# A change to a kernel

A Trainium2 kernel in Tile. Each change is traced through the code before it is run; then its result is given, and at the end why.

## The inputs

From the reference program:

~~~python
D_MODEL = 1024
BATCH = 1
SEQ = 512
DEPTH = 2
N_A_LAYERS = DEPTH // 2
N_B_LAYERS = DEPTH - N_A_LAYERS
D_FF = 256 * ((8 * D_MODEL // 3 + 255) // 256)
CONV_WIDTH = 3
HEAD_DIM = 64
N_HEADS = D_MODEL // (2 * HEAD_DIM)
Q_BLOCK = 128
EPS = 1e-6
LAMBDA_STD = 0.1
kernel_name = "yoco_shortconv_diffattn_macaron"
_drawn_inputs = setup_inputs
def setup_inputs(seed: int = 0) -> dict:
    key = jax.random.key(seed)
    ks = jax.random.split(key, 20)
    f32 = jnp.float32
    nrm = lambda k, shape, fan_in: jax.random.normal(k, shape, f32) * (fan_in ** -0.5)
    return {
        "x": jax.random.normal(ks[0], (BATCH, SEQ, D_MODEL), f32),
        "g_norm": 1.0 + 0.02 * jax.random.normal(ks[1], (DEPTH, 6, D_MODEL), f32),
        "w_ffn_gate": nrm(ks[2], (DEPTH, 2, D_MODEL, D_FF), D_MODEL),
        "w_ffn_up": nrm(ks[3], (DEPTH, 2, D_MODEL, D_FF), D_MODEL),
        "w_ffn_down": nrm(ks[4], (DEPTH, 2, D_FF, D_MODEL), D_FF),
        "w_conv_in": nrm(ks[5], (N_A_LAYERS, D_MODEL, 3 * D_MODEL), D_MODEL),
        "w_conv": nrm(ks[6], (N_A_LAYERS, CONV_WIDTH, D_MODEL), CONV_WIDTH),
        "w_conv_out": nrm(ks[7], (N_A_LAYERS, D_MODEL, D_MODEL), D_MODEL),
        "g_kv": 1.0 + 0.02 * jax.random.normal(ks[8], (D_MODEL,), f32),
        "w_kv": nrm(ks[9], (D_MODEL, 2 * D_MODEL), D_MODEL),
        "w_q": nrm(ks[10], (N_B_LAYERS, D_MODEL, D_MODEL), D_MODEL),
        "lambda_q1": LAMBDA_STD * jax.random.normal(ks[11], (N_B_LAYERS, HEAD_DIM), f32),
        "lambda_k1": LAMBDA_STD * jax.random.normal(ks[12], (N_B_LAYERS, HEAD_DIM), f32),
        "lambda_q2": LAMBDA_STD * jax.random.normal(ks[13], (N_B_LAYERS, HEAD_DIM), f32),
        "lambda_k2": LAMBDA_STD * jax.random.normal(ks[14], (N_B_LAYERS, HEAD_DIM), f32),
        "g_subln": 1.0 + 0.02 * jax.random.normal(ks[15], (N_B_LAYERS, 2 * HEAD_DIM), f32),
        "w_o": nrm(ks[16], (N_B_LAYERS, D_MODEL, D_MODEL), D_MODEL),
    }
def setup_inputs(seed=0):
    import zlib
    import numpy as np
    out = dict(_drawn_inputs(seed))
    spreads = {}
    factors = {'g_kv': 3.571, 'lambda_k2': 2.741, 'g_subln': 5.225}
    for name, (base, spread) in spreads.items():
        noise = np.random.default_rng([zlib.crc32(name.encode()), seed]).standard_normal(out[name].shape)
        drawn = base * np.exp(spread * noise) if base else spread * noise
        out[name] = __import__('jax').numpy.asarray(drawn.astype(out[name].dtype))
    for name, factor in factors.items():
        out[name] = (out[name] * factor).astype(out[name].dtype)
    return out
~~~

## The kernel

This version passes the check below.

~~~python
import math
from contextlib import ExitStack
import concourse.bass as bass
import concourse.tile as tile
from concourse import mybir
from concourse.masks import make_identity
from concourse._compat import with_exitstack
F32 = mybir.dt.float32
F32R = mybir.dt.float32r
BF16 = mybir.dt.bfloat16
AF = mybir.ActivationFunctionType
ALU = mybir.AluOpType
AX = mybir.AxisListType
PSUM = bass.MemoryType.PSUM
P = 128
D = 1024
S = 512
FF = 2816
NK = D // P
NF = FF // P
NH = 8
HD = 64
EPS = 1e-6
CHUNKS = [(0, 7), (7, 14), (14, 22)]
HALVES = [(0, 256), (256, 512)]
FULL = (0, 512)
HEAD_PAIRS = 3
TAIL = 4
POST_FIRST = 4
WUNITS = 7
TEMPS = 4
HALF_TEMPS = 10
RAW = 2
LAMBDA_INIT = 0.8 - 0.6 * math.exp(-0.3 * 1)
MASKED = -3.0e38
@with_exitstack
def yoco_kernel(ctx: ExitStack, tc, i, out):
    nc = tc.nc
    const = ctx.enter_context(tc.tile_pool(name="const", bufs=1))
    xpool = ctx.enter_context(tc.tile_pool(name="xpool", bufs=1))
    apool = ctx.enter_context(tc.tile_pool(name="apool", bufs=5 * NK))
    mpool = ctx.enter_context(tc.tile_pool(name="mpool", bufs=1))
    wraw = ctx.enter_context(tc.tile_pool(name="wraw", bufs=RAW))
    wsp = ctx.enter_context(tc.tile_pool(name="wsp", bufs=WUNITS))
    tpool = ctx.enter_context(tc.tile_pool(name="tpool", bufs=1))
    small = ctx.enter_context(tc.tile_pool(name="small", bufs=4))
    rpool = ctx.enter_context(tc.tile_pool(name="rpool", bufs=1))
    def slot(dtype, name):
        return apool.tile([P, S], dtype, tag="a", name=name)
    def parts_of(name):
        return slot(F32R, name + "_hi"), slot(F32R, name + "_lo")
    def large(dtype, name):
        return mpool.tile([P, 4, 2 + S], dtype, tag="l", name=name, bufs=2)
    def temp(n=S, name="t"):
        if n <= S // 2:
            return tpool.tile([P, S // 2], F32, tag="th", name=name, bufs=HALF_TEMPS)[:, :n]
        return tpool.tile([P, S], F32, tag="t", name=name, bufs=TEMPS)[:, :n]
    ps = ctx.enter_context(tc.tile_pool(name="ps", bufs=6, space=PSUM))
    pst = ctx.enter_context(tc.tile_pool(name="pst", bufs=2, space=PSUM))
    nc.scalar.preload_act_table_set("abs_reciprocal_sqrt_and_small")
    halves = {}
    for n in (D, 2 * HD):
        halves[n] = const.tile([P, P], F32, name=f"half{n}")
        nc.vector.memset(halves[n], -0.5 / n)
    eps = const.tile([P, 1], F32, name="eps")
    nc.vector.memset(eps, EPS)
    gn = const.tile([P, 12, NK], F32, name="gn")
    nc.scalar.dma_start(gn, i["gn"])
    gkv = const.tile([P, NK], F32, name="gkv")
    nc.scalar.dma_start(gkv, i["gkv"])
    wcv = const.tile([P, NK, 3], F32, name="wcv")
    nc.scalar.dma_start(wcv, i["wcv"])
    gsub = const.tile([P, 1], F32, name="gsub")
    nc.scalar.dma_start(gsub, i["gsub"])
    x = xpool.tile([P, NK, S], F32, name="x")
    for k in range(0, NK, 2):
        nc.sync.dma_start(x[:, k : k + 2, :256], i["x"][:, k : k + 2, :256])
    half_g = const.tile([P, 12, NK], F32, name="half_g")
    nc.vector.tensor_scalar_mul(half_g, gn, 0.5)
    def pair_of_units(name):
        hi = wsp.tile([P, 1024], F32R, tag="whi", name=name + "hi")
        lo = wsp.tile([P, 1024], F32R, tag="wlo", name=name + "lo")
        return hi, lo
    def unit(src, n):
        raw = wraw.tile([P, 1024], F32, tag="raw", name="raw")
        nc.sync.dma_start(raw[:, :n], src)
        hi, lo = pair_of_units("w")
        nc.scalar.copy(hi[:, :n], raw[:, :n])
        nc.vector.tensor_tensor(lo[:, :n], raw[:, :n], hi.bitcast(F32)[:, :n], op=ALU.subtract)
        return hi, lo
    def split(dst_hi, dst_lo, src, on_act=True):
        if on_act:
            nc.scalar.copy(dst_hi, src)
        else:
            nc.vector.tensor_copy(dst_hi, src)
        nc.vector.tensor_tensor(dst_lo, src, dst_hi.bitcast(F32), op=ALU.subtract)
    def products(acc, pairs, first=True, last=True):
        n = len(pairs)
        for j, (wh, wl, ah, al) in enumerate(pairs):
            nc.tensor.matmul(acc, wh, ah, start=first and j == 0, stop=False)
            nc.tensor.matmul(acc, wh, al, start=False, stop=False)
            nc.tensor.matmul(acc, wl, ah, start=False, stop=last and j == n - 1)
    def cols(u, k):
        return u[0][:, k * P : (k + 1) * P], u[1][:, k * P : (k + 1) * P]
    def sums(us, t):
        return [ps.tile([P, S], F32, tag="ps", name="acc")[:, : t[1] - t[0]] for _ in us]
    def projects(us, h, t, accs=None, ks=None, nk=None):
        accs = accs or sums(us, t)
        for k in ks or range(len(h)):
            hh, hl = h[k]
            for u, acc in zip(us, accs):
                pair = cols(u, k) + (hh[:, t[0] : t[1]], hl[:, t[0] : t[1]])
                products(acc, [pair], k == 0, k == (nk or len(h)) - 1)
        return accs
    def project(u, h, t):
        return projects([u], h, t)[0]
    def inv_rms(total, dst, n, by_log=False):
        y = temp(n, "n_y")
        if by_log:
            nc.scalar.activation(y, total, AF.Ln, bias=eps, scale=-2.0)
            nc.scalar.activation(y, y, AF.Exp, scale=-0.5)
        else:
            nc.scalar.activation(y, total, AF.Abs_reciprocal_sqrt, bias=eps, scale=-2.0)
        q = temp(n, "n_q")
        nc.scalar.square(q, y)
        nc.vector.scalar_tensor_tensor(q, total, -0.5 * EPS, q, op0=ALU.add, op1=ALU.mult)
        nc.vector.scalar_tensor_tensor(dst, q, 1.5, y, op0=ALU.add, op1=ALU.mult)
    def squares_of(accs, src, m):
        acc = accs[m % 2]
        if m < 2:
            nc.scalar.square(acc, src)
        else:
            sq = temp(src.shape[-1], "sq")
            nc.scalar.square(sq, src)
            nc.vector.tensor_tensor(acc, acc, sq, op=ALU.add)
    def total_of(accs, n):
        tot = pst.tile([P, S], F32, tag="st", name="tot")[:, :n]
        for j, acc in enumerate(accs):
            nc.tensor.matmul(tot, halves[D], acc, start=j == 0, stop=j == 1)
        return tot
    def new_h():
        return [parts_of("h") for _ in range(NK)]
    class Prenorm:
        def __init__(self, gi):
            self.gi, self.h = gi, new_h()
            self.r2 = rpool.tile([P, S], F32, tag="r2", name="r2")
        def hi(self, k, t):
            a, b = t
            nc.scalar.mul(self.h[k][0][:, a:b], x[:, k, a:b], gn[:, self.gi, k : k + 1])
        def lo(self, k, t):
            a, b = t
            hh, hl = self.h[k]
            nc.vector.scalar_tensor_tensor(
                hl[:, a:b],
                x[:, k, a:b],
                gn[:, self.gi, k : k + 1],
                hh.bitcast(F32)[:, a:b],
                op0=ALU.mult,
                op1=ALU.subtract,
            )
        def rest(self, t):
            a, b = t
            accs = [rpool.tile([P, S // 2], F32, tag=z, name=z) for z in ("xacc0", "xacc1")]
            for k in range(NK):
                squares_of(accs, x[:, k, a:b], k)
            inv_rms(total_of(accs, b - a), self.r2[:, a:b], b - a)
    class Store:
        def hi(self, k, t):
            a, b = t
            nc.sync.dma_start(out[:, k, a:b], x[:, k, a:b])
        def lo(self, k, t):
            pass
        def rest(self, t):
            pass
    def post(f, r1, c, t, after, ks=range(NK)):
        a, b = t
        for k in ks:
            d = temp(b - a, "d")
            nc.vector.scalar_tensor_tensor(d, f[k][:, a:b], c[:, k : k + 1], r1, op0=ALU.mult, op1=ALU.mult)
            nc.vector.tensor_tensor(x[:, k, a:b], x[:, k, a:b], d, op=ALU.add)
            after.hi(k, t)
            if k > 0:
                after.lo(k - 1, t)
        if k == NK - 1:
            after.lo(k, t)
    def run(steps):
        for _ in steps:
            pass
    def closing(groups, c, after, then, step=2):
        f = [slot(F32, "f") if p is None else p for p in groups.parts]
        faccs = [rpool.tile([P, S], F32, tag=z, name=z) for z in ("facc0", "facc1")]
        def finish(ms, t):
            a, b = t
            for m, acc in zip(ms, groups(ms, t)):
                if groups.parts[m] is None:
                    nc.scalar.copy(f[m][:, a:b], acc)
                else:
                    nc.vector.tensor_tensor(f[m][:, a:b], f[m][:, a:b], acc, op=ALU.add)
                squares_of([z[:, a:b] for z in faccs], f[m][:, a:b], m)
        def rms(t):
            a, b = t
            for m in range(NK - TAIL, NK):
                finish([m], t)
            r1 = temp(b - a, "r1")
            inv_rms(total_of([z[:, a:b] for z in faccs], b - a), r1, b - a)
            return r1
        for m in range(0, NK - TAIL, step):
            finish(range(m, m + step), FULL)
        one, two = HALVES
        post(f, rms(one), c, one, after)
        r1 = rms(two)
        ahead = then(one)
        next(ahead, None)
        after.rest(one)
        post(f, r1, c, two, after, range(POST_FIRST))
        next(ahead, None)
        post(f, r1, c, two, after, range(POST_FIRST, NK))
        run(ahead)
        after.rest(two)
        run(then(two))
    class Groups:
        def __init__(self, load, a, parts=None):
            self.load, self.a, self.units, self.begun = load, a, {}, ()
            self.parts = parts or [None] * NK
        def __call__(self, ms, t):
            for m in ms:
                if m not in self.units:
                    self.units[m] = self.load(m)
            us = [self.units[m] for m in ms]
            if self.begun and list(ms) == [0]:
                return projects(us, self.a, t, *self.begun)
            return projects(us, self.a, t)
        def begin(self, ks):
            if not self.begun:
                self.units[0] = self.load(0)
                self.begun = sums([0], FULL), None
            projects([self.units[0]], self.a, FULL, self.begun[0], ks, NK)
            self.begun = self.begun[0], range(ks[-1] + 1, NK)
    def ffn(l, s, h, pn, extra=None):
        r2 = pn.r2
        parts = [None] * NK
        load = lambda m: (unit(i["wg"][l, s, m], 1024), unit(i["wu"][l, s, m], 1024))
        us, act = [], []
        def gate(accs, t, a):
            p, q = t
            n = q - p
            g, up = accs
            gs = temp(n, "gs")
            nc.vector.tensor_tensor(gs, g, r2[:, p:q], op=ALU.mult)
            us = temp(n, "us")
            nc.vector.tensor_tensor(us, up, r2[:, p:q], op=ALU.mult)
            nc.scalar.activation(gs, gs, AF.Silu)
            nc.vector.tensor_tensor(us, us, gs, op=ALU.mult)
            split(a[0][:, p:q], a[1][:, p:q], us)
        def start():
            us.extend(load(m) for m in range(HEAD_PAIRS))
            act.extend(parts_of("act") for _ in range(HEAD_PAIRS))
        def head(t, first=False):
            if not us:
                start()
            if first:
                accs = [project(u, h, t) for m in range(2) for u in us[m]]
            else:
                accs = projects([*us[0], *us[1]], h, t)
            yield
            gate(accs[:2], t, act[0])
            gate(accs[2:], t, act[1])
            yield
            for m in range(2, HEAD_PAIRS):
                gate(projects(us[m], h, t), t, act[m])
        def body(after, then):
            for ci, (m0, m1) in enumerate(CHUNKS):
                a = act if ci == 0 else []
                for m in range(m0 + len(a), m1):
                    a.append(parts_of("act"))
                    gate(projects(load(m), h, FULL), FULL, a[-1])
                n = m1 - m0
                down = Groups(lambda m: unit(i["wd"][l, s, m][:, m0 * P : m1 * P], n * P), a, parts)
                if ci == 0 and extra is not None:
                    extra()
                if ci == len(CHUNKS) - 1:
                    closing(down, half_g[:, 6 * l + (1 if s == 0 else 5), :], after, then)
                    continue
                for m in range(NK):
                    (acc,) = down([m], FULL)
                    if parts[m] is None:
                        parts[m] = slot(F32, "f")
                        nc.scalar.copy(parts[m], acc)
                    else:
                        nc.vector.tensor_tensor(parts[m], parts[m], acc, op=ALU.add)
        head.start = start
        return head, body
    def conv(l, h, pn):
        r2 = pn.r2
        rr = rpool.tile([P, S], F32, tag="rr", name="rr")
        y, us, cus = [], [], []
        load = lambda m: [unit(i["wci"][j * NK + m], 1024) for j in (1, 2, 0)]
        def tile_of(m, t, accs):
            p, q = t
            n = q - p
            c, u, b = accs
            cs = temp(n, "cs")
            nc.scalar.copy(cs, c)
            if m == 0:
                nc.scalar.square(rr[:, p:q], r2[:, p:q])
            if p == 0:
                if m % 4 == 0:
                    z = large(F32, "cu")
                    nc.vector.memset(z[:, :, 0:2], 0.0)
                    cus.extend(z[:, k, :] for k in range(4))
                y.append(parts_of("y"))
            cu = cus[m]
            v = cu[:, 2 + p : 2 + q]
            nc.vector.tensor_tensor(v, u, cs, op=ALU.mult)
            nc.vector.tensor_tensor(v, v, rr[:, p:q], op=ALU.mult)
            z = temp(n, "z")
            nc.scalar.mul(z, v, wcv[:, m, 2:3])
            nc.vector.scalar_tensor_tensor(z, cu[:, 1 + p : 1 + q], wcv[:, m, 1:2], z, op0=ALU.mult, op1=ALU.add)
            nc.vector.scalar_tensor_tensor(z, cu[:, p:q], wcv[:, m, 0:1], z, op0=ALU.mult, op1=ALU.add)
            nc.vector.tensor_tensor(z, z, b, op=ALU.mult)
            nc.vector.tensor_tensor(z, z, r2[:, p:q], op=ALU.mult)
            split(y[m][0][:, p:q], y[m][1][:, p:q], z)
        def head(t):
            if t[0] == 0:
                us.extend(load(m) for m in range(2))
            accs = projects(us[0], h, t)
            yield
            tile_of(0, t, accs)
            yield
            tile_of(1, t, projects(us[1], h, t))
        def body(after, then):
            for m in range(2, NK):
                tile_of(m, FULL, projects(load(m), h, FULL))
            closing(Groups(lambda m: unit(i["wco"][m], 1024), y), gn[:, 6 * l + 3, :], after, then)
        return head, body
    def attention(l, h, pn, xkv):
        c = const
        ident = c.tile([P, P], F32, name="ident")
        make_identity(nc, ident)
        ident16 = c.tile([P, P], BF16, name="ident16")
        nc.vector.tensor_copy(ident16, ident)
        mask = c.tile([P, P], BF16, name="mask")
        nc.gpsimd.memset(mask, 0.0)
        nc.gpsimd.affine_select(
            out=mask, in_=mask, compare_op=ALU.is_ge, fill=MASKED, base=0, pattern=[[-1, P]], channel_multiplier=1
        )
        gs = c.tile([P, 1], F32, name="gs")
        nc.vector.tensor_scalar_mul(gs, gsub, 1.0 - LAMBDA_INIT)
        lam = temp(4 * HD, "lam")
        nc.scalar.dma_start(lam, i["lam"].broadcast_to([P, 4 * HD]))
        lprod = temp(2 * HD, "lprod")
        nc.vector.tensor_tensor(lprod, lam[:, : 2 * HD], lam[:, 2 * HD :], op=ALU.mult)
        lsum = c.tile([P, 2], F32, name="lsum")
        nc.vector.reduce_sum(lsum, lprod.rearrange("p (n d) -> p n d", d=HD), axis=AX.X)
        lexp = c.tile([P, 2], F32, name="lexp")
        nlam = c.tile([P, 1], F32, name="nlam")
        NB = S // P
        r2 = pn.r2
        us, qs = [], []
        def query(n, t, acc):
            a, b = t
            nc.vector.tensor_tensor(qs[n][:, a:b], acc, r2[:, a:b], op=ALU.mult)
        def head(t):
            if t[0] == 0:
                us.extend(unit(i["wq"][n], 1024) for n in range(4))
                qs.extend(slot(F32, "q") for _ in range(NH))
            accs = projects(us, h, t)
            yield
            for n, acc in enumerate(accs):
                query(n, t, acc)
        def body(after, then):
            table = tc.keep_in_program_order(nc.scalar.preload_act_table_set("natural_log_exp_and_others"))
            with tc.issue_after(table.ins):
                nc.scalar.activation(lexp, lsum, AF.Exp)
            nc.vector.tensor_tensor(nlam, lexp[:, 1:2], lexp[:, 0:1], op=ALU.subtract)
            nc.vector.tensor_scalar_add(nlam, nlam, -LAMBDA_INIT)
            hkv = new_h()
            for n in range(len(us), NH):
                query(n, FULL, project(unit(i["wq"][n], 1024), h, FULL))
                if n < NH - 1:
                    for k in range(3 * (n - 4), min(3 * (n - 3), NK)):
                        split(hkv[k][0], hkv[k][1], xkv[k])
            v = {}
            def values(half):
                accs = [ps.tile([P, S], F32, tag="ps", name="v_acc") for _ in range(NB)]
                for kk in range(NK // 2):
                    uh, ul = unit(i["wv"][half][:, kk * 1024 : (kk + 1) * 1024], 1024)
                    for j in range(2):
                        k = 2 * kk + j
                        for tt in range(NB):
                            ah, al = (z[:, tt * P : (tt + 1) * P] for z in hkv[k])
                            wh, wl = (z[:, j * S : (j + 1) * S] for z in (uh, ul))
                            nc.tensor.matmul(accs[tt], ah, wh, start=k == 0, stop=False)
                            nc.tensor.matmul(accs[tt], al, wh, start=False, stop=False)
                            nc.tensor.matmul(accs[tt], ah, wl, start=False, stop=k == NK - 1)
                for tt in range(NB):
                    v[half, tt] = parts_of("v")
                    split(*v[half, tt], accs[tt])
            kacc, ku, kq, aT, mixed, pv = {}, {}, {}, {}, {}, {}
            def keys(n, k0, k1):
                if k0 == 0:
                    kacc[n] = ps.tile([P, S], F32, tag="ps", name="k_acc")
                    ku[n] = unit(i["wk"][n], 1024)
                for k in range(k0, k1):
                    products(kacc[n], [cols(ku[n], k) + tuple(hkv[k])], k == 0, k == NK - 1)
                if k1 == NK:
                    split(kq[n][2], kq[n][3], kacc[n])
            def queries(n):
                hi, lo = pair_of_units("kq")
                kq[n] = [hi[:, :S], lo[:, :S], hi[:, S:], lo[:, S:]]
                split(kq[n][0], kq[n][1], qs[n])
            def scores(n, *qts):
                qh, ql, kh, kl = kq[n]
                nq = len(qts)
                top = small.tile([P, 2, nq], F32, tag="top", name="top")
                sc = []
                banks = [ps.tile([P, S], F32, tag="ps", name="sc") for _ in range(2)]
                at = 0
                for z, qt in enumerate(qts):
                    w = (qt + 1) * P
                    qq = slice(qt * P, w)
                    sc.append([bank[:, at : at + w] for bank in banks])
                    at += w
                    for j, (q, k) in enumerate(((qh, kh), (qh, kl), (ql, kh))):
                        for cc, s in enumerate(sc[z]):
                            r = slice(cc * HD, (cc + 1) * HD)
                            nc.tensor.matmul(s, q[r, qq], k[r, :w], start=j == 0, stop=False)
                    for cc, s in enumerate(sc[z]):
                        nc.tensor.matmul(s[:, qt * P :], ident16, mask, start=False, stop=True)
                        nc.vector.tensor_reduce(top[:, cc, z : z + 1], s, axis=AX.X, op=ALU.max)
                neg = small.tile([P, 2, nq], F32, tag="neg", name="neg")
                nc.vector.tensor_scalar_mul(neg, top, -(HD**-0.5))
                sums = small.tile([P, 2, nq], F32, tag="sums", name="sums")
                inv = small.tile([P, 2, nq], F32, tag="inv", name="inv")
                pe = {}
                for z, qt in enumerate(qts):
                    for cc in range(2):
                        pe[cc, z] = temp((qt + 1) * P, "e")
                        nc.scalar.activation(
                            pe[cc, z],
                            sc[z][cc],
                            AF.Exp,
                            bias=neg[:, cc, z : z + 1],
                            scale=HD**-0.5,
                            accum_out=sums[:, cc, z : z + 1],
                        )
                nc.vector.reciprocal(inv, sums)
                nl = small.tile([P, nq], F32, tag="nl", name="nl")
                nc.vector.tensor_scalar_mul(nl, inv[:, 1, :], nlam)
                for z, qt in enumerate(qts):
                    p, m = pe[0, z], pe[1, z]
                    nc.scalar.mul(m, m, nl[:, z : z + 1])
                    nc.vector.scalar_tensor_tensor(p, p, inv[:, 0, z : z + 1], m, op0=ALU.mult, op1=ALU.add)
                    mixed[n, qt] = p
            def block(z, j, qt):
                return z[:, (3 * j + qt) * P : (3 * j + NB) * P]
            def turn(n, qt):
                if qt == NB - 1:
                    aT[n] = [large(F32R, z).rearrange("p a b -> p (a b)")[:, : 13 * P] for z in ("aT_hi", "aT_lo")]
                tr = pst.tile([P, NB, P], F32, tag="st", name="tr")
                for j in range(qt + 1):
                    nc.tensor.transpose(tr[:, j, :], mixed[n, qt][:, j * P : (j + 1) * P], ident)
                dst = [z.rearrange("p (j s) -> p j s", s=P)[:, qt : 4 * qt + 1 : 3, :] for z in aT[n]]
                split(*dst, tr[:, : qt + 1, :])
            def attend(n):
                oacc = ps.tile([P, S], F32, tag="ps", name="oacc")
                e0 = (n % 4) * P
                for j in range(NB):
                    vh, vl = (z[:, e0 : e0 + P] for z in v[n // 4, j])
                    ah, al = (block(z, j, j) for z in aT[n])
                    q = slice(j * P, S)
                    nc.tensor.matmul(oacc[:, q], vh, ah, start=j == 0, stop=False)
                    nc.tensor.matmul(oacc[:, q], vh, al, start=False, stop=False)
                    nc.tensor.matmul(oacc[:, q], vl, ah, start=False, stop=j == NB - 1)
                nc.scalar.copy(qs[n], oacc)
                pv[n] = temp(S, "osq")
                nc.scalar.square(pv[n], qs[n])
            def sub_norm(n):
                tot = pst.tile([P, S], F32, tag="st", name="otot")
                nc.tensor.matmul(tot, halves[2 * HD], pv[n], start=True, stop=True)
                ro = temp(S, "ro")
                inv_rms(tot, ro, S, by_log=True)
                nc.vector.scalar_tensor_tensor(qs[n], qs[n], gs, ro, op0=ALU.mult, op1=ALU.mult)
            on = []
            wo = Groups(lambda m: unit(i["wo"][m], 1024), on)
            def normed(*ns):
                for n in ns:
                    on.append(parts_of("on"))
                    split(*on[n], qs[n])
            values(0)
            queries(0)
            keys(0, 0, NK)
            values(1)
            scores(0, 3)
            for n in range(NH):
                more = n < NH - 1
                scores(n, 2)
                if more:
                    queries(n + 1)
                    keys(n + 1, 0, 4)
                else:
                    normed(4, 5)
                    wo.begin(range(0, 4))
                if n > 0:
                    attend(n - 1)
                turn(n, 3)
                if more:
                    keys(n + 1, 4, NK)
                else:
                    wo.begin(range(4, 6))
                scores(n, 1, 0)
                if n > 0:
                    sub_norm(n - 1)
                if n == 5:
                    normed(0, 1, 2, 3)
                turn(n, 2)
                if more:
                    scores(n + 1, 3)
                turn(n, 1)
                turn(n, 0)
            normed(6)
            attend(NH - 1)
            sub_norm(NH - 1)
            normed(7)
            closing(wo, gn[:, 6 * l + 3, :], after, then, step=1)
        return head, body
    xkv = []
    def keep():
        for _ in range(2):
            z = large(F32, "xkv")
            xkv.extend(z[:, k, :S] for k in range(4))
        for k in range(NK):
            nc.vector.scalar_tensor_tensor(xkv[k], x[:, k, :], gkv[:, k : k + 1], pn.r2, op0=ALU.mult, op1=ALU.mult)
    subs = [
        lambda p: ffn(0, 0, p.h, p),
        lambda p: conv(0, p.h, p),
        lambda p: ffn(0, 1, p.h, p),
        lambda p: ffn(1, 0, p.h, p, keep),
        lambda p: attention(1, p.h, p, xkv),
        lambda p: ffn(1, 1, p.h, p),
    ]
    pn = Prenorm(0)
    head, body = subs[0](pn)
    head.start()
    for k in range(0, NK, 4):
        nc.sync.dma_start(x[:, k : k + 4, 256:], i["x"][:, k : k + 4, 256:])
    for t in HALVES:
        for k in range(NK):
            pn.hi(k, t)
            pn.lo(k, t)
        pn.rest(t)
        run(head(t, t[0] == 0))
    for j in range(1, len(subs)):
        nxt = Prenorm(2 * j)
        head, next_body = subs[j](nxt)
        body(nxt, head)
        body, pn = next_body, nxt
    body(Store(), lambda t: iter(()))
def _tiles(w):
    k, m = w.shape
    return w.reshape(k // P, P, m // P, P).transpose(2, 1, 0, 3).reshape(m // P, P, k)
def _cols(v):
    import numpy as np
    return np.moveaxis(v.reshape(*v.shape[:-1], NK, P), -1, 0)
def kernel(**inputs):
    import numpy as np
    import concourse.bacc as bacc
    from concourse.bass_utils import run_bass_kernel_spmd
    a = {k: np.asarray(v) for k, v in inputs.items()}
    stack = lambda w: np.stack([np.stack([_tiles(z) for z in y]) for y in w])
    w_kv = a["w_kv"]
    arrays = {
        "x": a["x"].reshape(S, NK, P).transpose(2, 1, 0),
        "gn": _cols(a["g_norm"].reshape(12, D)),
        "gkv": _cols(a["g_kv"]),
        "wg": stack(a["w_ffn_gate"]),
        "wu": stack(a["w_ffn_up"]),
        "wd": stack(a["w_ffn_down"]),
        "wci": _tiles(a["w_conv_in"][0]),
        "wcv": np.moveaxis(_cols(a["w_conv"][0]), 1, 2),
        "wco": _tiles(a["w_conv_out"][0]),
        "wk": _tiles(w_kv[:, :D]),
        "wv": w_kv[:, D:].reshape(NK, P, 2, S).transpose(2, 1, 0, 3).reshape(2, P, NK * S),
        "wq": _tiles(a["w_q"][0]),
        "wo": _tiles(a["w_o"][0]),
        "lam": np.stack([a[n][0] for n in ("lambda_q1", "lambda_q2", "lambda_k1", "lambda_k2")]).reshape(1, 4 * HD),
        "gsub": a["g_subln"].reshape(P, 1),
    }
    arrays = {f"in_{k}": np.ascontiguousarray(v) for k, v in arrays.items()}
    nc = bacc.Bacc("TRN2", target_bir_lowering=False, num_devices=1)
    aps = {
        k[3:]: nc.dram_tensor(k, v.shape, mybir.dt.from_np(v.dtype), kind="ExternalInput").ap()
        for k, v in arrays.items()
    }
    out = nc.dram_tensor("out_x", (P, NK, S), F32, kind="ExternalOutput").ap()
    with tile.TileContext(nc) as tc:
        yoco_kernel(tc, aps, out)
    r = run_bass_kernel_spmd(nc, [arrays], core_ids=[0])
    y = np.asarray(r.results[0]["out_x"])
    return np.ascontiguousarray(y.transpose(2, 1, 0)).reshape(1, S, D)
~~~

## The check

Each version is built for the chip and then run in the instruction-level simulator with its race detector on. The run must end, and the outputs must be finite and agree with the reference within bounds. A version can fail by a data race, a semaphore race, a deadlock, NaN or inf, wrong values, a read of memory that it has not written, or a refusal by the build. The simulator fills memory that was never written with NaN and refuses most reads of bytes that still belong to an earlier tile. Tile gives a tile its slot at its first write; tiles of one tag take their slots in the order in which the code first writes them, while other ready work may be reordered; a deadlock over slots is found when the kernel is built.

## Change 1, to the kernel above

~~~diff
--- before.py
+++ after.py
@@ -22,6 +22,7 @@
 HD = 64
 EPS = 1e-6
 CHUNKS = [(0, 7), (7, 14), (14, 22)]
+LAST_CHUNKS = [(0, 8), (8, 16), (16, 22)]
 HALVES = [(0, 256), (256, 512)]
 FULL = (0, 512)
 HEAD_PAIRS = 3
@@ -73,20 +74,24 @@
     gsub = const.tile([P, 1], F32, name="gsub")
     nc.scalar.dma_start(gsub, i["gsub"])
     x = xpool.tile([P, NK, S], F32, name="x")
-    for k in range(0, NK, 2):
-        nc.sync.dma_start(x[:, k : k + 2, :256], i["x"][:, k : k + 2, :256])
+    def load_x(k, n, t):
+        nc.sync.dma_start(x[:, k : k + n, t[0] : t[1]], i["x"][:, k : k + n, t[0] : t[1]])
     half_g = const.tile([P, 12, NK], F32, name="half_g")
     nc.vector.tensor_scalar_mul(half_g, gn, 0.5)
     def pair_of_units(name):
         hi = wsp.tile([P, 1024], F32R, tag="whi", name=name + "hi")
         lo = wsp.tile([P, 1024], F32R, tag="wlo", name=name + "lo")
         return hi, lo
-    def unit(src, n):
+    def unit(src, n, pieces=1, between=lambda: None):
         raw = wraw.tile([P, 1024], F32, tag="raw", name="raw")
-        nc.sync.dma_start(raw[:, :n], src)
         hi, lo = pair_of_units("w")
-        nc.scalar.copy(hi[:, :n], raw[:, :n])
-        nc.vector.tensor_tensor(lo[:, :n], raw[:, :n], hi.bitcast(F32)[:, :n], op=ALU.subtract)
+        for j in range(pieces):
+            if j > 0:
+                between()
+            z = slice(j * n // pieces, (j + 1) * n // pieces)
+            nc.sync.dma_start(raw[:, z], src[:, z])
+            nc.scalar.copy(hi[:, z], raw[:, z])
+            nc.vector.tensor_tensor(lo[:, z], raw[:, z], hi.bitcast(F32)[:, z], op=ALU.subtract)
         return hi, lo
     def split(dst_hi, dst_lo, src, on_act=True):
         if on_act:
@@ -164,14 +169,6 @@
             for k in range(NK):
                 squares_of(accs, x[:, k, a:b], k)
             inv_rms(total_of(accs, b - a), self.r2[:, a:b], b - a)
-    class Store:
-        def hi(self, k, t):
-            a, b = t
-            nc.sync.dma_start(out[:, k, a:b], x[:, k, a:b])
-        def lo(self, k, t):
-            pass
-        def rest(self, t):
-            pass
     def post(f, r1, c, t, after, ks=range(NK)):
         a, b = t
         for k in ks:
@@ -183,6 +180,7 @@
                 after.lo(k - 1, t)
         if k == NK - 1:
             after.lo(k, t)
+    idents = []
     def run(steps):
         for _ in steps:
             pass
@@ -220,26 +218,92 @@
         run(then(two))
     class Groups:
         def __init__(self, load, a, parts=None):
-            self.load, self.a, self.units, self.begun = load, a, {}, ()
+            self.load, self.a, self.units, self.begun = load, a, {}, {}
             self.parts = parts or [None] * NK
+        def take(self, m):
+            if m not in self.units:
+                self.units[m] = self.load(m)
+            return self.units[m]
         def __call__(self, ms, t):
-            for m in ms:
-                if m not in self.units:
-                    self.units[m] = self.load(m)
-            us = [self.units[m] for m in ms]
-            if self.begun and list(ms) == [0]:
-                return projects(us, self.a, t, *self.begun)
+            us = [self.take(m) for m in ms]
+            if ms[0] in self.begun and t == FULL:
+                return projects(us, self.a, t, *self.begun[ms[0]])
             return projects(us, self.a, t)
-        def begin(self, ks):
-            if not self.begun:
-                self.units[0] = self.load(0)
-                self.begun = sums([0], FULL), None
-            projects([self.units[0]], self.a, FULL, self.begun[0], ks, NK)
-            self.begun = self.begun[0], range(ks[-1] + 1, NK)
+        def begin(self, m, ks):
+            accs = self.begun[m][0] if m in self.begun else sums([m], FULL)
+            projects([self.take(m)], self.a, FULL, accs, ks, NK)
+            self.begun[m] = accs, range(ks[-1] + 1, NK)
+    class ByTokens:
+        def __init__(self, src, gi):
+            self.src = src
+            self.f = {}
+            self.g = [slot(F32, "g") for _ in range(2)]
+            for z, half in enumerate(self.g):
+                nc.scalar.dma_start(half, i["gtok"][:, z * S : (z + 1) * S].broadcast_to([P, S]))
+                nc.vector.tensor_scalar_mul(half, half, 0.5)
+            self.x = {}
+            for z in range(2):
+                both = large(F32, "xt").rearrange("p a b -> p (a b)")
+                for j in range(4):
+                    self.x[2 * z + j // 2, j % 2] = both[:, j * S : (j + 1) * S]
+        def turn(self, tt):
+            for half in range(2):
+                tr = pst.tile([P, S], F32, tag="st", name="xtr")
+                for j in range(4):
+                    nc.tensor.transpose(
+                        tr[:, j * P : (j + 1) * P], x[:, 4 * half + j, tt * P : (tt + 1) * P], idents[0]
+                    )
+                nc.scalar.copy(self.x[tt, half], tr)
+        def __call__(self, m0, m1, a, last):
+            us = {}
+            order = [(tt, half) for half in range(2) for tt in range(S // P)]
+            for tt, half in sorted(order) if last else order:
+                if half not in us:
+                    us[half] = [
+                        unit(self.src[half][:, m * S : (m + 2) * S], 2 * S) for m in range(m0, m1, 2)
+                    ]
+                acc = ps.tile([P, S], F32, tag="ps", name="d_acc")
+                for k in range(m1 - m0):
+                    ah, al = (z[:, tt * P : (tt + 1) * P] for z in a[k])
+                    wh, wl = (z[:, k % 2 * S : (k % 2 + 1) * S] for z in us[half][k // 2])
+                    nc.tensor.matmul(acc, ah, wh, start=k == 0, stop=False)
+                    nc.tensor.matmul(acc, al, wh, start=False, stop=False)
+                    nc.tensor.matmul(acc, ah, wl, start=False, stop=k == m1 - m0 - 1)
+                if m0 == 0:
+                    self.f[tt, half] = slot(F32, "f")
+                    nc.scalar.copy(self.f[tt, half], acc)
+                else:
+                    f = self.f[tt, half]
+                    nc.vector.tensor_tensor(f, f, acc, op=ALU.add)
+                if last:
+                    self.finish(tt, half)
+        def finish(self, tt, half):
+            f = self.f[tt, half]
+            if half == 0:
+                self.sums = small.tile([P, 2], F32, tag="fsum", name="fsum")
+            sq = slot(F32, "sq")
+            nc.scalar.activation(sq, f, AF.Square, accum_out=self.sums[:, half : half + 1])
+            nc.vector.tensor_tensor(self.scaled(tt, half), f, self.g[half], op=ALU.mult)
+            if half == 0:
+                return
+            tot = small.tile([P, 1], F32, tag="ftot", name="ftot")
+            nc.vector.tensor_scalar(
+                tot, self.sums[:, 0:1], self.sums[:, 1:2], -0.5 / D, op0=ALU.add, op1=ALU.mult
+            )
+            r = small.tile([P, 1], F32, tag="fr", name="fr")
+            inv_rms(tot, r, 1)
+            for z in range(2):
+                y = self.scaled(tt, z)
+                nc.vector.scalar_tensor_tensor(y, y, r, self.x[tt, z], op0=ALU.mult, op1=ALU.add)
+                nc.sync.dma_start(out[tt][:, z * S : (z + 1) * S], y)
+        def scaled(self, tt, half):
+            if (tt, half, "s") not in self.f:
+                self.f[tt, half, "s"] = slot(F32, "fg")
+            return self.f[tt, half, "s"]
     def ffn(l, s, h, pn, extra=None):
         r2 = pn.r2
         parts = [None] * NK
-        load = lambda m: (unit(i["wg"][l, s, m], 1024), unit(i["wu"][l, s, m], 1024))
+        load = lambda m, *cut: (unit(i["wg"][l, s, m], 1024, *cut), unit(i["wu"][l, s, m], 1024))
         us, act = [], []
         def gate(accs, t, a):
             p, q = t
@@ -252,8 +316,8 @@
             nc.scalar.activation(gs, gs, AF.Silu)
             nc.vector.tensor_tensor(us, us, gs, op=ALU.mult)
             split(a[0][:, p:q], a[1][:, p:q], us)
-        def start():
-            us.extend(load(m) for m in range(HEAD_PAIRS))
+        def start(*cut):
+            us.extend(load(m, *(cut if m == 0 else ())) for m in range(HEAD_PAIRS))
             act.extend(parts_of("act") for _ in range(HEAD_PAIRS))
         def head(t, first=False):
             if not us:
@@ -268,12 +332,21 @@
             yield
             for m in range(2, HEAD_PAIRS):
                 gate(projects(us[m], h, t), t, act[m])
-        def body(after, then):
-            for ci, (m0, m1) in enumerate(CHUNKS):
+        def body(after=None, then=None):
+            chunks = CHUNKS if then else LAST_CHUNKS
+            if not then:
+                by_tokens = ByTokens(i["wdt"], 11)
+            for ci, (m0, m1) in enumerate(chunks):
                 a = act if ci == 0 else []
                 for m in range(m0 + len(a), m1):
                     a.append(parts_of("act"))
                     gate(projects(load(m), h, FULL), FULL, a[-1])
+                if not then:
+                    by_tokens(m0, m1, a, ci == len(chunks) - 1)
+                    if ci == 0:
+                        for tt in range(S // P):
+                            by_tokens.turn(tt)
+                    continue
                 n = m1 - m0
                 down = Groups(lambda m: unit(i["wd"][l, s, m][:, m0 * P : m1 * P], n * P), a, parts)
                 if ci == 0 and extra is not None:
@@ -337,6 +410,7 @@
         c = const
         ident = c.tile([P, P], F32, name="ident")
         make_identity(nc, ident)
+        idents.append(ident)
         ident16 = c.tile([P, P], BF16, name="ident16")
         nc.vector.tensor_copy(ident16, ident)
         mask = c.tile([P, P], BF16, name="mask")
@@ -494,25 +568,27 @@
             scores(0, 3)
             for n in range(NH):
                 more = n < NH - 1
-                scores(n, 2)
                 if more:
                     queries(n + 1)
                     keys(n + 1, 0, 4)
-                else:
+                scores(n, 2)
+                if not more:
                     normed(4, 5)
-                    wo.begin(range(0, 4))
+                    wo.begin(0, range(0, 4))
                 if n > 0:
                     attend(n - 1)
                 turn(n, 3)
                 if more:
                     keys(n + 1, 4, NK)
                 else:
-                    wo.begin(range(4, 6))
+                    wo.begin(0, range(4, 6))
                 scores(n, 1, 0)
                 if n > 0:
                     sub_norm(n - 1)
                 if n == 5:
                     normed(0, 1, 2, 3)
+                if not more:
+                    wo.begin(1, range(0, 6)); wo.begin(2, range(0, 6))
                 turn(n, 2)
                 if more:
                     scores(n + 1, 3)
@@ -541,21 +617,28 @@
     ]
     pn = Prenorm(0)
     head, body = subs[0](pn)
-    head.start()
-    for k in range(0, NK, 4):
-        nc.sync.dma_start(x[:, k : k + 4, 256:], i["x"][:, k : k + 4, 256:])
-    for t in HALVES:
-        for k in range(NK):
-            pn.hi(k, t)
-            pn.lo(k, t)
-        pn.rest(t)
-        run(head(t, t[0] == 0))
+    one, two = HALVES
+    def first(k, n, t):
+        load_x(k, n, t)
+        for j in range(k, k + n):
+            pn.hi(j, t)
+            pn.lo(j, t)
+    first(0, 2, one)
+    head.start(2, lambda: (first(2, 2, one), first(4, 2, one), first(6, 2, one)))
+    ahead = head(one, True)
+    next(ahead)
+    pn.rest(one)
+    first(0, 4, two)
+    first(4, 4, two)
+    run(ahead)
+    pn.rest(two)
+    run(head(two))
     for j in range(1, len(subs)):
         nxt = Prenorm(2 * j)
         head, next_body = subs[j](nxt)
         body(nxt, head)
         body, pn = next_body, nxt
-    body(Store(), lambda t: iter(()))
+    body()
 def _tiles(w):
     k, m = w.shape
     return w.reshape(k // P, P, m // P, P).transpose(2, 1, 0, 3).reshape(m // P, P, k)
@@ -583,6 +666,8 @@
         "wv": w_kv[:, D:].reshape(NK, P, 2, S).transpose(2, 1, 0, 3).reshape(2, P, NK * S),
         "wq": _tiles(a["w_q"][0]),
         "wo": _tiles(a["w_o"][0]),
+        "wdt": a["w_ffn_down"][1, 1].reshape(NF, P, 2, S).transpose(2, 1, 0, 3).reshape(2, P, NF * S),
+        "gtok": a["g_norm"].reshape(12, D)[11:],
         "lam": np.stack([a[n][0] for n in ("lambda_q1", "lambda_q2", "lambda_k1", "lambda_k2")]).reshape(1, 4 * HD),
         "gsub": a["g_subln"].reshape(P, 1),
     }
@@ -592,9 +677,9 @@
         k[3:]: nc.dram_tensor(k, v.shape, mybir.dt.from_np(v.dtype), kind="ExternalInput").ap()
         for k, v in arrays.items()
     }
-    out = nc.dram_tensor("out_x", (P, NK, S), F32, kind="ExternalOutput").ap()
+    out = nc.dram_tensor("out_x", (S // P, P, D), F32, kind="ExternalOutput").ap()
     with tile.TileContext(nc) as tc:
         yoco_kernel(tc, aps, out)
     r = run_bass_kernel_spmd(nc, [arrays], core_ids=[0])
     y = np.asarray(r.results[0]["out_x"])
-    return np.ascontiguousarray(y.transpose(2, 1, 0)).reshape(1, S, D)
+    return y.reshape(1, S, D)
~~~

### Trace

**Step 1. The diff, hunk by hunk.**
- `LAST_CHUNKS` gives the last feed-forward 8, 8 and 6 pairs.
- `load_x` replaces the input loop. `unit` gains `pieces` and `between`, over tags `raw`, `whi`, `wlo`.
- `Store` goes and `idents` comes.
- `Groups` gets `take`, and `begun` becomes a dict keyed by m (tag `ps`).
- `ByTokens` is new: `slot` (tag `a`) for `g`, `f`, `sq`, `fg`; `large` (tag `l`) for `xt`; `pst`; and new `small` tags `fsum`, `ftot`, `fr`.
- `ffn.start`, `load` and `body` take optional arguments; the last `body()` uses `ByTokens`.
- The attention loop moves `queries`/`keys` ahead of `scores(n, 2)` and adds `wo.begin(1..)` and `wo.begin(2..)`.
- The opening sequence is interleaved. The host adds `wdt` and `gtok`, and the output becomes `(4, 128, 1024)`.

**Step 2. `unit` in pieces and the opening.** With pieces=2, n=1024, the slices are 0:512 and 512:1024, each loaded, copied and subtracted. `between` runs once for m=0: of its two units (`wg`, `wu`), `load` passes `*cut` to `wg` alone. So the lambda runs once, and `first(2..)`, `first(4..)`, `first(6..)` are issued once. Could this order spoil `x`? It loads `x` and writes `h` before any update of `x`; Tile tracks these RAW dependencies. It is harmless. `first(0, 2, one)` covers k=0,1, so all eight k of half one are written before `head(one, True)`. `next(ahead)` stops at the first yield, after the four projections; `pn.rest(one)` then writes `r2[:, :256]` before `gate` reads it. Half two is written before `run(head(two))`.

**Step 3. `Groups`.** At n=7, `on` holds 0..5 after `normed(4, 5)`. `begin(0, range(0,4))` opens with start at k=0; `nk`=8 keeps stop off. `begin(0, range(4,6))` continues in the same bank. `begin(1, range(0,6))` and `begin(2, ...)` open two more banks. In `closing`, step=1, ms=[0], [1], [2] with FULL hit `begun` and finish over `range(6, 8)`, with stop at k=7. Banks of `ps`: three held accumulators, two score banks, one `oacc`, six of six; earlier score banks are freed by their exponentials. Each open group has its own bank, so `first_mm` clears nobody else's bits, as the Trainium skill's PSUM page describes the zero region. It closes.

**Step 4. Reordered keys.** Live `ps` banks at n=1: sc(1,3) two, `k_acc` one, sc(1,2) two, `oacc` one: six. `whi` holds kq[1], kq[2], ku[2]: three of seven. `qs[n+1]` is written before the loop. Nothing is short.

**Step 5. Operands of `ByTokens`.** `gtok` is `[1, 1024]`; the slices broadcast to `[P, 512]`, and 0.5 matches the old `half_g` row 11. `wdt[half]` is `[P, 22*512]`; `m*S:(m+2)*S` is 1024 columns. Matmul `ah` is `[P, 128]`, `wh` is `[P, 512]`, one bank. Transposes go F32 to F32 into `pst` and ScalarE evacuates. `idents[0]` was written in attention. `turn` reads `x` after its last update. The total uses -0.5/D, which `inv_rms` scales by -2, so signs agree. The three products are ah·wh, al·wh, ah·wl, as before. Numerically it is sound.

**Step 6. Space in SBUF, in bytes per partition.** The passing sum is close to the limit, so it is added up.
- apool 40×2048 = 81920; x 16384; mpool 2×8224 = 16448; wraw 8192; wsp 14×4096 = 57344.
- tpool 4×2048 + 10×1024 = 18432.
- rpool: r2 2048, xacc 2×1024, facc 2×2048, rr 2048 = 10240.
- Subtotal 208960.
- const with tiles padded to 32 bytes: two halves 1024, gn 384, half_g 384, wcv 96, gkv 32, ident 512, ident16 256, mask 256, and eps, gsub, gs, lsum, lexp, nlam at 32 each = 192; 3136 in all. Running sum 212096.
- small before: top, neg, sums, inv, nl, each 4 bufs × 32 = 640. Sum 212736.

The Trainium skill's SBUF page gives 224 KiB less 16 KiB of descriptor scratch: 212992. The passing version has 256 bytes left. The change adds `fsum`, `ftot` and `fr` to `small`, each a new tag with 4 buffers: 3 × 4 × 32 = 384. The new sum is 213120, which is 128 bytes over. No other pool shrinks: `bufs` values and the rpool tags (`facc0`, `rr` still used by other layers) all stay. All pools are entered on `ctx` and live together, so nothing overlaps.

**Step 7. Slots of tag `a` in the last feed-forward.** Do 40 slots suffice? `h` is 16, needed until the gates of chunk 2. `self.g` is 2, read in `finish` in the last chunk. Chunk 0 has 8 pairs, 16: total 34. `f` takes 8 more; six fit. The seventh copy waits, but the remaining `d_acc` groups use `ps` banks, finish reading the acts and free them. Chunk 0 gets through.

Chunk 1: h 16 + g 2 + f 8 = 26, leaving 14. Pairs m=8..14 fill 14. Pair m=15 needs tiles 41 and 42. The earlier acts are released only after all eight `(tt, half)` groups read them, and each group needs a[7] to stop; six banks cannot hold eight open groups. `h` waits for chunk 2, whose act tiles come later in the tag. No slot frees: a cycle that no schedule avoids.

**Step 8. Chunk 2 and the tail.** It has 12 acts; `sq` and `fg` follow as `h` and acts die. It adds nothing new.

**Step 9. Weighing.** Two faults stand. The slot cycle is met only while the schedule is being walked with the pools in place. The pool sizes overrun SBUF by 128 bytes with the stated 32-byte padding, and that is met when the pools are given room. The printed lines do not show the allocator's exact limit; if it had a little more, the slot deadlock would be the result instead. The forecast is a refusal for lack of space, with the deadlock over tag `a` as the near alternative.

Verdict before the run: the build refuses it (chance of passing: 3 in 100).

### Result

The version was refused by the build.

~~~text
ValueError: Not enough space for pool "rpool" with 10 kb per partition, max_allocated=0 in MemoryType.SB. There was 9.71875 kb per partition left
  Pool allocated at kernel.py:48
  line 682, in kernel: yoco_kernel(tc, aps, out)
~~~

## Trying a fix

Step 6 found it: `rpool` needs 10240 bytes and 9952 are left, a lack of 288 against step 6's 128. Sharing old `small` tags returns the 384 bytes of `fsum`, `ftot` and `fr`. Step 7's two excess `a` slots go by loading `g` in the last chunk.

~~~diff
--- before.py
+++ after.py
@@ -238,8 +238,4 @@
             self.src = src
             self.f = {}
-            self.g = [slot(F32, "g") for _ in range(2)]
-            for z, half in enumerate(self.g):
-                nc.scalar.dma_start(half, i["gtok"][:, z * S : (z + 1) * S].broadcast_to([P, S]))
-                nc.vector.tensor_scalar_mul(half, half, 0.5)
             self.x = {}
             for z in range(2):
@@ -257,4 +253,9 @@
         def __call__(self, m0, m1, a, last):
             us = {}
+            if last:
+                self.g = [slot(F32, "g") for _ in range(2)]
+                for z, g in enumerate(self.g):
+                    nc.scalar.dma_start(g, i["gtok"][:, z * S : (z + 1) * S].broadcast_to([P, S]))
+                    nc.vector.tensor_scalar_mul(g, g, 0.5)
             order = [(tt, half) for half in range(2) for tt in range(S // P)]
             for tt, half in sorted(order) if last else order:
@@ -281,5 +282,5 @@
             f = self.f[tt, half]
             if half == 0:
-                self.sums = small.tile([P, 2], F32, tag="fsum", name="fsum")
+                self.sums = small.tile([P, 2], F32, tag="sums", name="fsum")
             sq = slot(F32, "sq")
             nc.scalar.activation(sq, f, AF.Square, accum_out=self.sums[:, half : half + 1])
@@ -287,9 +288,9 @@
             if half == 0:
                 return
-            tot = small.tile([P, 1], F32, tag="ftot", name="ftot")
+            tot = small.tile([P, 1], F32, tag="neg", name="ftot")
             nc.vector.tensor_scalar(
                 tot, self.sums[:, 0:1], self.sums[:, 1:2], -0.5 / D, op0=ALU.add, op1=ALU.mult
             )
-            r = small.tile([P, 1], F32, tag="fr", name="fr")
+            r = small.tile([P, 1], F32, tag="inv", name="fr")
             inv_rms(tot, r, 1)
             for z in range(2):
~~~

With 384 bytes returned, `rpool` should fit with 96 to spare. In chunks 0 and 1 tag `a` holds `h` 16, acts 16 and `f` 8, exactly 40. In the last chunk `h` 16, `f` 8, acts 12 and `g` 2 make 38, and `h` dies before the tail. The shared `small` tags are idle after attention. The remaining risk is the exact fit of 40 slots, or a fault in the code that the build never reached; a pass is likely. Chance of passing: 80 in 100.

The patched version passed the check.

The pass confirms that `rpool` now fits and that no cycle over tag `a` remains. The five edits ran together, so none is proven alone; the patched version was not run on a chip. The patch cures both shortages for the check and keeps the change, but loads `g` no earlier than the last chunk. `half_g` was another place to find bytes: three of its twelve rows are read.

## Why change 1 failed

The message supplies the deciding rule: pools open together must all fit in a partition, and the pool that is refused, `rpool`, need not be the one that grew. Before the change the attention tags alone made up `small`, which left a spare 96 bytes. For tag `a` the rule is that tiles that must be live together may not outnumber its 40 slots.

On a chip. The build refuses this version, so no program exists and nothing reaches a chip.

The trace in hindsight. The verdict was right, and step 6 decided it with the three tags and 384 bytes.

Two of its figures are false. "256 bytes left" should be 96, and "128 bytes over" should be 288; step 9 repeats the 128. By the message, 160 bytes lie outside its sum; whether in the limit or in a reservation is not printed.

Step 7's cycle follows from the code but was not run: 16 + 2 + 8 + 16 = 42 tiles for 40 slots. The patched version lacks it: `g` is made only under `if last:`, which leaves exactly 40 in chunks 0 and 1. The result settles which of step 9's two faults the build reports first; the allocator's exact limit stays unprinted.

To carry over. When a change adds tags to any SBUF pool in a kernel whose SBUF is nearly full, count each new tag as padded slot size times `bufs` and compare their sum with the remaining margin. The roughly 208 KiB on the SBUF page is too coarse to settle a few hundred bytes.
